# A change to a kernel

A Trainium2 kernel in raw Bass. Each change is traced through the code before it is run; then its result is given, and at the end why.

## The inputs

From the reference program:

~~~python
D_MODEL = 1024
BATCH = 1
SEQ = 256
DEPTH = 2
GRID_W = 64
CTX_LEN = 256
HEAD_DIM = 64
N_SLOTS = D_MODEL // HEAD_DIM
CONV_CH = D_MODEL // 2
CONV_W = 3
NA_HEADS = N_SLOTS // 2
NA_ROWS = 8
NA_COLS = 16
SWA_HEADS = N_SLOTS // 2
SWA_KV_HEADS = max(1, SWA_HEADS // 4)
SWA_WINDOW = 128
BLOCK = 128
DIFF_HEADS = N_SLOTS // 4
D_FF = 256 * math.ceil(8 * D_MODEL / 3 / 256)
N_EXPERTS = 8
TOP_K = 2
D_FF_EXPERT = D_FF // 2
ROPE_THETA = 10000.0
EPS = 1e-6
NEG = -1e30
N_EVEN = (DEPTH + 1) // 2
N_ODD = DEPTH // 2
NA_W = NA_HEADS * HEAD_DIM
EV_Q = 3 * CONV_CH + NA_W
EV_KV = 2 * NA_W
EV_OUT = CONV_CH + NA_W
C_Q = SWA_HEADS * HEAD_DIM
C_KV = SWA_KV_HEADS * HEAD_DIM
D_QK = DIFF_HEADS * 2 * HEAD_DIM
D_V = DIFF_HEADS * 2 * HEAD_DIM
OD_Q = C_Q + D_QK
OD_KV = 2 * C_KV + D_QK + D_V
OD_OUT = C_Q + D_V
DEPTH_2 = 1
A_HEAD_DIM = 64
A_HEADS_PER_GROUP = 4
A_GROUPS = ((128, 1), (512, 4), (2048, 16))
A_HEADS = A_HEADS_PER_GROUP * len(A_GROUPS)
B_HEADS = 8
B_NOPE = 64
def setup_inputs(seed=0):
    out = dict(first_inputs(seed))
    for name, value in second_inputs(seed + 1).items():
        if name != "x":
            out[name + "_2"] = value
    return out
def setup_inputs(seed=0):
    import zlib
    import numpy as np
    out = dict(_drawn_inputs(seed))
    spreads = {}
    factors = {'ev_q_g': 8.0,
     'ev_k_g': 8.0,
     'ev_rpb': 8.0,
     'od_cq_g': 8.0,
     'od_ck_g': 8.0,
     'od_sink': 8.0,
     'od_dq_g': 8.0,
     'od_dk_g': 5.448,
     'od_lam_q1': 3.032,
     'od_lam_k2': 5.406,
     'b_gate_2': 8.0,
     'mla_q_norm_2': 3.251,
     'od_subln_g': 3.112}
    for name, (base, spread) in spreads.items():
        noise = np.random.default_rng([zlib.crc32(name.encode()), seed]).standard_normal(out[name].shape)
        drawn = base * np.exp(spread * noise) if base else spread * noise
        out[name] = jnp.asarray(drawn.astype(out[name].dtype))
    for name, factor in factors.items():
        out[name] = (out[name] * factor).astype(out[name].dtype)
    return out
~~~

## The kernel

This version passes the check below. Parts that the changes do not touch are left out, as marked.

~~~python
import itertools
import math
from collections import Counter
from contextlib import ExitStack
import numpy as np
import concourse.bass as bass
from concourse import mybir
F32 = mybir.dt.float32
R32 = mybir.dt.float32r
U32 = mybir.dt.uint32
I32 = mybir.dt.int32
ALU = mybir.AluOpType
ACT = mybir.ActivationFunctionType
AX = mybir.AxisListType
D = 1024
# ... lines 16 to 18 left out
KT = D // 128
# ... lines 20 to 49 left out
    for name, key in (("n1a", "norm1_g"), ("n2a", "norm2_g")):
# ... lines 51 to 128 left out
        self.at, self.now, self.sems, self.counting, self.by = {}, Counter(), {}, True, {}
# ... lines 130 to 141 left out
class Due:
    def __init__(self, book, past=()):
        self.book, self.past = book, dict(past)
    def __call__(self, *events):
        if self.book.counting:
            return []
        out = {}
        for event in events:
            sem, at = self.book.at[event]
            if self.past.get(sem, 0) < at:
                self.past[sem] = out[sem] = at
        return [(self.book.sems[sem], at) for sem, at in out.items()]
    def inner(self):
        return Due(self.book, self.past)
class Weight:
    def __init__(self, name, shape, at=None, turned=False):
        self.name, self.at, self.turned = name, [(0, n) for n in shape] if at is None else at, turned
    def __getitem__(self, idx):
        idx = idx if isinstance(idx, tuple) else (idx,)
        spans, out = list(self.at), []
        for span in spans:
# ... lines 163 to 169 left out
            else:
                lo, hi, _ = want.indices(b - a)
# ... lines 172 to 183 left out
        at = [p for p in self.at if not (isinstance(p, tuple) and isinstance(p[0], tuple))]
# ... lines 185 to 192 left out
        key = w.key()
        if key not in self.start:
# ... lines 195 to 213 left out
def _build(nc, ctx, I, cst_d, scr_d, out_d, packed):
    W = {name: Weight(name, SHAPES[name]) for name in WEIGHTS}
    book = Book()
# ... lines 217 to 241 left out
    GBC, SM = E0(2048), E0(384)
    EXPO = E0(8)
    SLOT0 = E0.col
    WORK = SLOT0 + 3 * 4096
# ... lines 246 to 258 left out
    LA = Region("in", WORK)
# ... lines 260 to 267 left out
    TMa = LA.some(2, 512)
# ... lines 269 to 274 left out
    XQ = [XSa[i // 2][:, (i % 2) * 512:(i % 2 + 1) * 512] for i in range(4)]
    slot_e = [slot(WORK + n) for n in (0, 4096, 14336, 18432, 22528)]
# ... lines 277 to 305 left out
    GATE, SELM, RANK = M(16), M(16), M(16)
# ... lines 307 to 309 left out
    SHR = M(16)
    MACC = M.some(2, 1024)
# ... lines 312 to 325 left out
    QA, KA, VA = v3(S(1536), 6), v3(S(1536), 6), v3(S(1536), 2)
    QCT, KCT = v3(S.pair(1024), 4), v3(S.pair(512), 2)
# ... lines 328 to 357 left out
    class Tile:
# ... lines 359 to 365 left out
        def hi(self):
            return v3(slot_hi[self.slot][:, 0:self.k * self.n], self.k)
    TILES = []
    lent = {}
    place, bank_of, emptied = {}, {}, {}
    def bank(*key):
        return PS[bank_of[key]]
    def empties(key, *events):
        if book.counting:
            emptied.setdefault(key, []).extend(events)
# ... lines 376 to 379 left out
    SSN = [SM[:, 80 + 8 * i:88 + 8 * i] for i in range(8)]
# ... lines 381 to 405 left out
    NORM = {
        "a": dict(after="x", free=[],
                  xs=[V[:, 0:1024], V[:, 1024:2048]] + XSa, tm=TMa, out=AT4a, tiles=4, mod=[
            groups("n1a", sc1, sh1, 0), groups("n1a", sc1, sh1, 1)]),
        "f": dict(after=("o", 0), free=[("prod", "o", 0, 1, 3), ("res", ("o", 0), 1, 3)],
                  xs=XSf * 2, tm=TMf, out=AT4f, tiles=4, mod=[
            groups("n2a", sc2, sh2, 0), groups("n2a", sc2, sh2, 1)]),
        "o": dict(after=("ff2", 1), free=[("prod", "ff2", 1, 1, 3), ("res", ("ff2", 1), 1, 3)],
                  xs=XSo * 2, tm=TMo, out=AT4o, tiles=4, mod=[
            groups("n1b", sc1b, sh1b, 0), groups("n1b", sc1b, sh1b, 1)]),
        "s": dict(after="moe", free=[("moe_h", 0), ("moe_h", 1)],
                  xs=XSs, tm=TMs, out=AT2s, tiles=2, mod=[((lambda k: col("norm_mix_pre_2", k)), None, [("vt",)])]),
        "t": dict(after="mix", free=[("post", "mix", t, h) for t in range(2) for h in range(2)],
                  xs=XSt, tm=TMt, out=AT2t, tiles=2, mod=[((lambda k: col("norm_mlp_pre_2", k)), None, [("vt",)])]),
    }
    for N, w in NORM.items():
        w["out_free"] = w["tm_free"] = w["free"]
        w["xs_free"] = lambda t, N=N, w=w: w["free"] + ([("nt", N, 0, 6)] if t > 1 and w["tiles"] == 4 and N != "a" else [])
# ... lines 424 to 433 left out
    ODD_UNITS = [(k, t) for k, n in (("cq", 2), ("dq", 2), ("ckv", 4), ("dk", 4)) for t in range(n)]
# ... lines 435 to 442 left out
    def pt_free(r, ex):
        i = r * 8 + ex - 2
        return [("scat", i // 8, i % 8, 1, 1)] if i >= 0 else []
    def hd_free(r, ex, c, name):
        i = (r * 8 + ex) * 3 + c - 2
        return [(name, i // 24, i // 3 % 8, i % 3)] if i >= 0 else []
    def next_tiles(at, *events):
        n = max([place[event] for event in events], default=0)
        busy = max([i for i in range(max(n - 4, 0), n) if not TILES[i].sums], default=0)
        while at["tile"] < len(TILES):
            i, t = at["tile"], TILES[at["tile"]]
            if t.gate != at["gate"] or t.slot not in at["slots"] or i >= n + at["sums" if t.sums else "ahead"] or (t.prev is not None and t.prev >= min(n - 1, busy)):
                return
            at["tile"] += 1
            yield i, t
    def again(e, at, body):
# ... lines 459 to 461 left out
        outer, before = at["due"], Counter(book.now)
        with e.If(taken == 1):
            at.update(due=outer.inner(), gate="again")
            body(1)
            at.update(due=outer, gate="")
        with e.Else():
            for name, n in list(book.now.items()):
                if n > before[name]:
                    if before[name]:
                        e.wait_ge(book.sems.get(name), before[name])
                    e.sem_inc(book.sems.get(name), n - before[name])
# ... lines 473 to 482 left out
    class Unit:
        def __init__(self, qk, v, group, cols, first, last, n, pre, sink=None, diff=False, skew=False):
            self.qk, self.v, self.group, self.cols, self.first, self.last = qk, v, group, cols, first, last
            self.n, self.pre, self.sink, self.diff, self.skew = n, pre, sink, diff, skew
            self.total = sum(k[1] for k in qk[0][1])
    class Heads:
        def __init__(self, units, lag, p, pt, fin):
            self.units, self.lag, self.p, self.pt, self.fin = units, lag, p, pt, fin
            self.slot_of, self.held, self.sums, self.gates, self.ring = {}, {}, {}, {}, "5"
            c = 0
            for i, u in enumerate(units):
                for x in range(len(u.qk)):
                    self.slot_of[i, x] = c % len(p)
                    self.held[i, x] = c - len(p)
                    c += 1
            self.order = [(i, x) for i, u in enumerate(units) for x in range(len(u.qk))]
# ... lines 499 to 506 left out
    HEADS = {}
# ... lines 508 to 542 left out
    def l1_units():
# ... lines 544 to 557 left out
        for t in range(2):
            for h in range(4):
                qk = []
                for i in range(2):
                    r = slice(i * 64, i * 64 + 64)
                    qk.append((sub(DQ3, r, h, slice(t * 128, (t + 1) * 128)),
# ... lines 564 to 567 left out
                out.append(Unit(qk, v, 2 + t, slice(h * 128, (h + 1) * 128), h == 0, h == 3, [n, n + 1], pre,
# ... lines 569 to 571 left out
    HEADS["a1"] = Heads(l1_units(), 2, [XN[0], XN[1], XR[0], XR[1], XR[3], TC, TS], XT,
                        {**{t: (YNo[t], 4, sub(YT, slice(None), slice(0, 4)), t * 128) for t in range(2)},
                         **{2 + t: (YNo[t], 4, sub(YT, slice(None), slice(4, 8)), t * 128) for t in range(2)}})
    def dil_units():
# ... lines 576 to 578 left out
        for t in range(2):
            for h in range(12):
# ... lines 581 to 585 left out
                out.append(Unit([(q, keys)], v, (t, g // 2), slice(at, at + 64), h in (0, 8), h == 11, [t * 12 + h], pre))
        return out
    HEADS["a2"] = Heads(dil_units(), 3, Ps, PTs, {(t, 1): (YA[t], 2, OAT, t * 128) for t in range(2)})
    def mla_units():
# ... lines 590 to 592 left out
        for t in range(2):
            for h in range(8):
# ... lines 595 to 597 left out
                out.append(Unit([(q, keys)], v, t, slice(h * 64, (h + 1) * 64), h == 0, h == 7, [t * 8 + h], pre))
        return out
    HEADS["a3"] = Heads(mla_units(), 3, Ps, PTs, {t: (YBs[t], 4, OBT, t * 128) for t in range(2)})
    over = {
        "a0": dict(fresh=[("qhi", "k", 3), ("qlo", "k", 3)], masks=[], out_free=[]),
        "a1": dict(fresh=[("ht", "dk", 3), ("olo", "dk", 3), ("orot", "dk", 3)], masks=[("l1",)],
                   out_free=[("prod", "od", "dk", 3)]),
        "a2": dict(fresh=[("gate", 3, 1), *normed_lo("s", 0)], masks=[("msk2",)], out_free=[("gate", 3, 1)]),
        "a3": dict(fresh=[("pv", "a2", 23), ("latl", 1, 1)], masks=[], out_free=[("gate", 3, 1)]),
    }
# ... lines 608 to 614 stand in the diff
        u.n = [u.n]
    def fin_done(st, group):
        return [("fhi", st, group), ("flo", st, group)]
    CH = ((0, 512), (512, 512), (1024, 384))
    CONV = dict(c=512, u=1024, g=0)
    FEATS = [(nm, j) for j in range(4) for nm in "cug"]
    FILLED = [16 + (i + 1) * 80 // 28 if i < 27 else 96 for i in range(40)]
    CONV_AT = {f: min(i for i in range(-1, 40) if ([16] + FILLED)[i + 1] >= 8 * (n + 1)) for n, f in enumerate(FEATS)}
    ODD = ((0, 512, "cq"), (512, 512, "dq"), (1792, 512, "dv"), (1024, 256, "ckv"), (1280, 512, "dk"))
    def tensor_program(e):
        due = Due(book)
        state = dict(tile=0, due=due, gate="", sums=iter(()), loads=None, adds=None)
        open_slots, turn_of = [0, 1, 2] + slot_e, Counter()
        last_in, after_slot, holder = {}, {}, {}
        def done(name, *key):
            if book.counting:
                place[name, *key] = state["tile"]
            return did(name, *key)
        def use(src, k, n, gate=""):
            i = state["tile"]
            state["tile"] += 1
            if book.counting:
                s = min(state["loads"] or open_slots, key=lambda s: last_in.get(s, s - 100))
                packed.place(src)
                TILES.append(Tile(src, k, n, s, last_in.get(s), gate))
                last_in[s] = i
            t = TILES[i]
            for s, n_ in state["due"](("hi", i), ("lo", i)):
                e.wait_ge(s, n_)
            return t, t.hi(), t.lo()
        def sums(p, jj):
            l, part = MODS[p][:2]
            o = part * D + jj * 256
            i = state["tile"]
            state["tile"] += 1
            if book.counting:
                src = W["ada_w"][l, :, o:o + 256].t()
                packed.place(src)
                s = min(state["adds"] or open_slots, key=lambda s: last_in.get(s, s - 100))
                TILES.append(Tile(src, 2, 1024, s, last_in.get(s), ""))
                TILES[i].sums, TILES[i].done = (p, jj), ("msum", p, jj)
# ... lines 656 to 686 left out
        def proj(key, x, nt, K, src, n, ready, ring="8", stop=True):
            bs = [take(ring, *key, t) for t in range(nt)]
            kc = 2048 // n
            for k0 in range(0, K, kc):
                m = min(kc, K - k0)
                tile, hi, lo = use(src[k0 * 128:(k0 + m) * 128, :], m, n)
# ... lines 693 to 704 left out
                    consumed(tile, "prod", *key, nt - 1)
            return bs
        def feat(key, x, src, f0, m, ntok, ready, ring):
            tile, hi, lo = use(src[:, f0 * 128:(f0 + m) * 128], KT, m * 128)
# ... lines 709 to 720 left out
            consumed(tile, "prod", *key, (m - 1) // per)
        def convolved():
            w = W["ev_w_in"][0]
            for f in range(0, 12, 2):
                two = [(CONV[nm] + j * 128, CONV[nm] + j * 128 + 128) for nm, j in FEATS[f:f + 2]]
                tile, hi, lo = use(w.columns(*two), KT, 256)
# ... lines 727 to 736 left out
                                consumed(tile, "prod", "conv", *key)
# ... lines 738 to 741 left out
        def mod_product(p, hf, kh, ring="m"):
# ... lines 743 to 747 left out
            tile, hi, lo = use(W["ada_w"][l, kh * 512:kh * 512 + 512, at:at + 512], 4, 512)
# ... lines 749 to 765 left out
        def norm_turn(N, p):
            w = NORM[N]
            for k0 in range(0, KT, 2):
# ... lines 769 to 775 left out
                m.then_inc(*done("nt", N, p, k0))
# ... lines 777 to 832 left out
        def head_turn(key, src, n, ready, ring="8"):
# ... lines 834 to 857 left out
        state.update(sums=iter(SUMS[0:2]), loads=(0, 1), adds=(2,))
# ... lines 859 to 866 left out
        state.update(loads=None, adds=None)
# ... lines 868 to 957 left out
        def hidden(r, ex, c):
            f0, fw = CH[c]
            bs = {nm: take("8", "h" + nm, r, ex, c) for nm in ("1", "3")}
            for k0 in (0, 4):
                for nm in ("1", "3"):
                    tile, hi, lo = use(W["moe_w" + nm][0, ex, k0 * 128:(k0 + 4) * 128, f0:f0 + fw], 4, fw,
# ... lines 964 to 990 left out
        def experts(r):
            gather(r, 0)
            for ex in range(8):
# ... lines 994 to 1001 left out
                for k0 in range(0, 11, 2):
                    m_ = min(2, 11 - k0)
                    tile, hi, lo = use(W["moe_w2"][0, ex, k0 * 128:(k0 + m_) * 128, :], m_, D, "again" if r else "")
# ... lines 1005 to 1041 left out
        for n in range(4):
# ... lines 1043 to 1047 left out
            for t in range(2):
# ... lines 1049 to 1051 left out
                m.then_inc(*done("gate", n, t))
# ... lines 1053 to 1088 left out
        for k0 in range(0, 32, 2):
            tile, hi, lo = use(W["w_ff2_2"][k0 * 128:(k0 + 2) * 128, :], 2, D)
# ... lines 1091 to 1103 left out
                consumed(tile, "prod", "mlp2", 1, 1)
    def scalar_program(e):
        at = dict(tile=0, due=Due(book), gate="", ahead=2, sums=2, slots={0, 1, 2, *slot_e})
        def due(*events):
            return at["due"](*events)
        def feed(*events):
            for i, t in next_tiles(at, *events):
                if t.sums:
                    continue
                for s, n in due((f"raw{t.slot}", i)):
                    e.wait_ge(s, n)
                e.activation(t.hi(), t.raw(), ACT.Copy).then_inc(*did("hi", i))
# ... lines 1116 to 1151 left out
        def high(name, key, dst, src, *events):
            for s, n in due(*events):
                e.wait_ge(s, n)
            e.activation(dst, src, ACT.Copy).then_inc(*did(name, *key))
        def attend(st, fill=None):
            A = HEADS[st]
            for i in A.steps():
# ... lines 1159 to 1198 left out
                if A.has(j) and A.units[j].last:
                    g = A.units[j].group
                    _, nc_, dst, t0 = A.fin[g]
# ... lines 1202 to 1205 left out
        e.dma_start(VT[:, 0:sum(n for _, n in VECTORS)], I["vectors"]).then_inc(*did("vt", by=16))
# ... lines 1207 to 1220 left out
        at["ahead"] = 2
        for v, x in enumerate((I["c"], I["c_ctx"].rearrange("(o n) -> o n", o=1))):
# ... lines 1223 to 1226 left out
        def head_squares(w, t):
            feed(("prod", "l0", w, t))
            c = (4 if w == "k" else 0) + t
            for s, n in due(("prod", "l0", w, t), *([("hrd", *l0_head(c - 2))] if c > 1 else normed_lo("a", 1))):
                e.wait_ge(s, n)
            e.activation(TMa[c % 2], bank("l0", w, t), ACT.Square).then_inc(*did("hsq", w, t))
        def head_hi(w, t, dst):
            feed(("ht", w, t))
            high("qhi", (w, t), dst[0][:, :, t * 128:(t + 1) * 128], v3(XQ[t], 4), ("qsc", w, t))
        for t in range(4):
            head_squares("q", t)
        for t in range(4):
            feed(("prod", "l0", "v", t))
            if t % 2:
                for s, n in due(("prod", "l0", "v", t), ("nt", "a", 0, 6)):
                    e.wait_ge(s, n)
                e.activation(V3[:, t, :], bank("l0", "v", t), ACT.Copy).then_inc(*did("v_a", "l0", t))
                empties(("l0", "v", t), ("v_a", "l0", t))
# ... lines 1245 to 1253 left out
        def convolved(i):
            for j in range(4):
# ... lines 1256 to 1259 left out
                    e.activation(GC[:, (j % 2) * 512:(j % 2 + 1) * 512], bank("conv", "c", j), ACT.Copy).then_inc(*did("cg", j))
                    empties(("conv", "c", j), ("cg", j))
# ... lines 1262 to 1268 stand in the diff
        norm_square("f", 0)
        norm_square("f", 1)
# ... lines 1271 to 1276 left out
        at["slots"].add(slot_f)
# ... lines 1278 to 1298 left out
        for i, nm in enumerate(("od_cq_g", "od_ck_g", "od_dq_g", "od_dk_g")):
            e.dma_start(GAIN[:, i * 64:(i + 1) * 64], I[nm].broadcast_to([128, 64])).then_inc(*did("l1", "g", i, by=16))
        for i, nm in enumerate(("od_lam_q1", "od_lam_k1", "od_lam_q2", "od_lam_k2")):
# ... lines 1302 to 1436 left out
        def rope_copied(n_, t):
            feed(("ht", "s", n_, t))
            if t:
                dst = (QA if n_ < 2 else KA)[:, (n_ % 2) * 3:(n_ % 2) * 3 + 3, t * 128:(t + 1) * 128]
# ... lines 1441 to 1467 left out
        for g in range(2):
# ... lines 1469 to 1473 left out
            for t in range(2):
# ... lines 1475 to 1477 left out
                e.activation(SQs[t][:, 0:w_], bank("lat", g, t)[:, 0:w_], ACT.Square,
                             accum_out=SSN[2 * g + t][:, 0:1]).then_inc(*did("lsq", g, t))
# ... lines 1480 to 1526 left out
        def post_square(name, bk, half, junk, cols_, *events):
            for t in range(2):
                feed(*events)
                past = [("psq", name, half, 0)] if t else [("psq", name, 0, 1)] if half else []
                for s, n in due(*events, *past):
# ... lines 1532 to 1546 left out
        at["slots"].add(slot_t)
# ... lines 1548 to 1554 left out
            high("thh", (f0,), HIDt[0][:, f0:f0 + 2, :], v3(RLt[2 + c % 2], 2), ("tsq", f0))
        for k0 in range(0, 30, 2):
            feed(("mlp2p", k0))
# ... lines 1558 to 1564 stand in the diff
            at["chain"] += 1
            return did("v", at["chain"])
        def linked():
# ... lines 1568 to 1587 stand in the diff
            for s, n in due((f"raw{t.slot}", i), ("cb",), *gm_free(p)):
                e.wait_ge(s, n)
            for c in range(2):
                for v in range(nv):
                    k = 2 * jj + c
                    x = GM_OF[p][:, v * 8 + k:v * 8 + k + 1] if gate else MODT_OF[p][:, 2 * k + v:2 * k + v + 1]
                    junk = slot_sum[t.slot][:, (c * nv + v) % 2 * 1024:(c * nv + v) % 2 * 1024 + 1024]
                    m = e.scalar_tensor_tensor(out=junk, in0=slot_raw[t.slot][:, c * 1024:c * 1024 + 1024], scalar=1.0,
                                               in1=CB[:, v * D:(v + 1) * D], op0=ALU.mult, op1=ALU.mult, accum_out=x)
                    if (c, v) == (1, nv - 1):
                        m.then_inc(*did("msum", p, jj))
                    elif v == nv - 1:
# ... lines 1600 to 1606 stand in the diff
            bias = VT[:, VROW["ada_b"] + l * 48 + part * 8:VROW["ada_b"] + l * 48 + part * 8 + 8]
            for s, n in due(("msum", p, 3)):
                e.wait_ge(s, n)
            if gate:
                x, b3 = v3(GM_OF[p][:, 0:8 * nv], nv), bias.rearrange("p (o k) -> p o k", o=1).broadcast_to([128, nv, 8])
            else:
                x = MODT_OF[p].rearrange("p (k v) -> p k v", v=2)[:, :, 0:nv]
# ... lines 1614 to 1620 stand in the diff
                e.wait_ge(s, n)
            e.tensor_copy(G16[0:n_, :], bank("gt", p)[0:n_, 0:128]).then_inc(*did("gcp", p))
            empties(("gt", p), ("gcp", p))
        def low(name, key, dst, src, hi, *events):
            for s, n in due(*events):
                e.wait_ge(s, n)
            e.tensor_tensor(dst, src, hi.bitcast(F32), ALU.subtract).then_inc(*did(name, *key))
        def means(name, key, x, w_, *events):
            for s, n in due(*events):
                e.wait_ge(s, n)
            e.tensor_scalar(x, x, 1.0 / w_, EPS, ALU.mult, ALU.add).then_inc(*did(name, *key))
# ... lines 1632 to 1641 left out
        def norm_turned(N, p):
            w = NORM[N]
            sc, sh, gains = w["mod"][p]
            for k0 in range(0, KT, 2):
                feed(("nt", N, p, k0))
                c = p * 4 + k0 // 2
                if k0 % 4 == 0:
                    for s, n in due(("nt", N, p, k0), *gains, *(tm_free(N, c)), *w["tm_free"]):
                        e.wait_ge(s, n)
                    for k in (k0, k0 + 1):
                        o = slice((k - k0) * 256, (k - k0) * 256 + 256)
                        i_ = bank("nt", N, p, k0)[:, o]
                        if sh is None:
                            m = e.tensor_scalar(w["tm"][c % 3][:, o], i_, sc(k), None, ALU.mult)
                        else:
                            m = e.tensor_scalar(w["tm"][c % 3][:, o], i_, sc(k), sh(k), ALU.mult, ALU.add)
                    m.then_inc(*did("ntm_v", N, p, k0))
                    empties(("nt", N, p, k0), ("ntm_v", N, p, k0))
                if k0:
# ... lines 1661 to 1667 stand in the diff
            e.scalar_tensor_tensor(out=s3, in0=s3, scalar=1.0, in1=VT[:, VROW[name]:VROW[name] + 8], op0=ALU.add,
                                   op1=ALU.mult).then_inc(*did("gain", name, v))
        def row(p, hf):
# ... lines 1671 to 1676 left out
        def spread(p, hf):
            feed(("spread", p, hf))
            for s, n in due(("spread", p, hf)):
                e.wait_ge(s, n)
# ... lines 1681 to 1692 stand in the diff
                            ALU.mult).then_inc(*did("hn", *key))
        def divided(st, group, bk, den, nh, y, *events):
            for s, n in due(*events):
# ... lines 1696 to 1699 left out
            e.tensor_tensor(v3(y[:, 0:nh * 64], nh), v3(bk[:, 0:nh * 64], nh),
                            den.rearrange("p (h o) -> p h o", o=1).broadcast_to([128, nh, 64]),
                            ALU.mult).then_inc(*did("fy", st, group))
            empties(("o", st, group), ("fy", st, group))
        def finished(st, u, j):
            A, g = HEADS[st], u.group
            feed(("pv", st, j))
            if st in ("a0", "a3"):
                divided(st, g, bank("o", st, g), DEN[:, g * 8:g * 8 + 8], 8, A.fin[g][0], ("pv", st, j),
                        *([("fin", st, g - 2)] if g > 1 else []), *A.fresh)
            elif st == "a1" and not u.diff:
# ... lines 1711 to 1713 left out
                e.tensor_tensor(RD[:, r], SNK, NEGM[:, r], ALU.add).then_inc(*did("fw", "snk", g))
                for s, n in due(("fwe", "snk", g)):
                    e.wait_ge(s, n)
                e.tensor_tensor(DEN[:, r], DEN[:, r], RD[:, r], ALU.add).then_inc(*link())
                divided(st, g, bank("o", st, g), DEN[:, r], 8, A.fin[g][0], *([("v", at["chain"])]), ("pv", st, j))
            elif st == "a1":
                y = A.fin[g][0]
                head_norm(("fin", g), bank("o", st, g), 4, 128, XR[2], SSN[g], y, ("fin", "a1", g - 2), ("pv", st, j))
                for s, n in due(("hn", "fin", g), ("lam_u",)):
# ... lines 1723 to 1725 left out
                empties(("o", st, g), ("hn", "fin", g))
            else:
# ... lines 1728 to 1745 left out
                e.tensor_tensor(m4, WM[:, 24:28], WM[:, 28:32], ALU.add).then_inc(*link())
                for s, n in linked():
                    e.wait_ge(s, n)
                e.tensor_tensor(m4, m4, WM[:, 32:36], ALU.add).then_inc(*link())
# ... lines 1750 to 1764 left out
                e.tensor_tensor(y3, y3, t3, ALU.add).then_inc(*link())
# ... lines 1766 to 1770 left out
                e.tensor_tensor(y3, y3, t3, ALU.add).then_inc(*did("fy", st, g))
                empties(("o", st, (t, 0)), ("fy", st, g))
                empties(("o", st, (t, 1)), ("fy", st, g))
        def attend(st, fill=None):
            A = HEADS[st]
            for i in A.steps():
                if fill:
                    fill(i)
                if A.has(i):
                    u = A.units[i]
                    for x, (_, keys) in enumerate(u.qk):
# ... lines 1782 to 1786 left out
                        for _, kn, mask in keys:
                            if mask is not None and not u.skew:
                                e.tensor_tensor(b[:, o:o + kn], b[:, o:o + kn], mask, ALU.add).then_inc(*link())
# ... lines 1790 to 1829 left out
                if A.has(j) and A.units[j].last:
                    g = A.units[j].group
                    _, nc_, dst, t0 = A.fin[g]
                    feed(("fin", st, g))
                    low("flo", (st, g), dst[1][:, 0:nc_, t0:t0 + 128], v3(bank("fin", st, g)[:, 0:nc_ * 128], nc_),
                        dst[0][:, 0:nc_, t0:t0 + 128], ("fhi", st, g))
# ... lines 1836 to 1838 left out
        def gated(stage, half, t, bk, g, tmp, *events):
            for s, n in due(*events):
# ... lines 1841 to 1845 left out
        at["ahead"] = 4
# ... lines 1847 to 1851 left out
        spread(1, 1)
        at["ahead"] = 2
        gain("n1a", sc1, 0, 0, 1)
# ... lines 1855 to 1866 stand in the diff
                e.wait_ge(s, n)
            e.tensor_scalar(XQ[t], bank("ht", w, t), col("ev_q_g" if w == "q" else "ev_k_g"), 0.125 if w == "q" else 1.0,
                            ALU.mult, ALU.mult).then_inc(*did("qsc", w, t))
# ... lines 1870 to 1877 stand in the diff
                for s, n in due(("prod", "l0", "v", t), ("nt", "a", 1, 6)):
                    e.wait_ge(s, n)
                e.tensor_copy(V3[:, t, :], bank("l0", "v", t)).then_inc(*did("v_v", "l0", t))
# ... lines 1881 to 1888 stand in the diff
            l0_turned("k", t, KT3)
        def convolved(i):
            for j in range(4):
                g, cv = GC[:, (j % 2) * 512:(j % 2 + 1) * 512], CV0[j]
                if i == CONV_AT["u", j] + 1:
# ... lines 1894 to 1904 left out
                    e.scalar_tensor_tensor(out=two(cv), in0=CU3[:, :, 1:257], scalar=taps[1], in1=two(cv), op0=ALU.mult,
                                           op1=ALU.add).then_inc(*link())
                    for s, n in linked():
                        e.wait_ge(s, n)
                    e.scalar_tensor_tensor(out=two(cv), in0=CU3[:, :, 2:258], scalar=taps[2], in1=two(cv), op0=ALU.mult,
                                           op1=ALU.add).then_inc(*did("cw", j))
# ... lines 1911 to 1913 left out
                        e.wait_ge(s, n)
                    e.tensor_tensor(cv, cv, bank("conv", "g", j), ALU.mult).then_inc(*did("cv", j))
                    empties(("conv", "g", j), ("cv", j))
# ... lines 1917 to 1925 stand in the diff
                c = half * 4 + t
                gated(("o", 0), half, t, bank("o", 0, half, t),
                      GBC[:, (t // 2) * D + half * 512:(t // 2) * D + half * 512 + 512], TMPa[c % 4],
# ... lines 1929 to 1938 left out
        at["slots"].add(slot_f)
# ... lines 1940 to 1991 left out
        e.tensor_reduce(LM[:, 0:2], LP.rearrange("p (a b) -> p a b", a=2), AX.X, ALU.add).then_inc(*did("lam_s"))
# ... lines 1993 to 1999 left out
        def odd_unit(kind, t):
            b = bank("od", kind, t)
            w_, g = (128, 1) if kind == "ckv" else (512, dict(cq=0, dq=2, dk=3)[kind])
            nh, c = w_ // 64, ODD_UNITS.index((kind, t))
# ... lines 2004 to 2006 left out
            heads = lambda x: x.rearrange("p (h f) -> p h f", h=nh)
# ... lines 2008 to 2093 left out
        for t in range(2):
# ... lines 2095 to 2108 left out
            e.tensor_scalar(one(MX, 4), one(MX, 3), 1.0, None, ALU.add).then_inc(*link())
# ... lines 2110 to 2123 left out
            e.scalar_tensor_tensor(out=SELM[:, r], in0=iot, scalar=one(IX, 1), in1=SELM[:, r], op0=ALU.is_equal,
                                   op1=ALU.add).then_inc(*did("sel", t))
# ... lines 2126 to 2136 left out
        def onehots(r):
            iota = CM[:, IOTS:IOTS + 128]
            src = RANK
            if r:
                src = SHR
# ... lines 2142 to 2180 left out
        def scattered(r, ex):
            for t in range(2):
                for half in range(2):
                    feed(("scat", r, ex, t, half))
                    b, dst = bank("scat", r, ex, t, half), MACC[t][:, half * 512:half * 512 + 512]
# ... lines 2186 to 2219 left out
        for t in range(2):
# ... lines 2221 to 2225 left out
            e.tensor_tensor(h_t[t], h_t[t], MACC[t], ALU.add).then_inc(*did("moe_h", t))
# ... lines 2227 to 2230 left out
        def rotate(x0, x1, c, sn, tmp, event, *events):
# ... lines 2232 to 2240 left out
            e.tensor_tensor(x1, tmp[3], tmp[1], ALU.add).then_inc(*did(*event))
        def rope_copied(n_, t):
            feed(("ht", "s", n_, t))
            if t == 0:
                for s, n in due(("ht", "s", n_, t)):
                    e.wait_ge(s, n)
                dst = (QA if n_ < 2 else KA)[:, (n_ % 2) * 3:(n_ % 2) * 3 + 3, t * 128:(t + 1) * 128]
                e.tensor_copy(dst, v3(bank("ht", "s", n_, t)[:, 0:384], 3)).then_inc(*did("sqk_v", n_, t))
                empties(("ht", "s", n_, t), ("sqk_v", n_, t))
        def lat_turned(g, t):
# ... lines 2251 to 2259 left out
            dst = [d[:, :, t * 128:(t + 1) * 128] for d in (KCT if g else QCT)]
# ... lines 2261 to 2281 left out
        for g in range(2):
# ... lines 2283 to 2287 left out
            for t in range(2):
                b, w_, ss, c = bank("lat", g, t), 256 if g else 512, SSN[2 * g + t][:, 0:1], 8 + 2 * g + t
# ... lines 2290 to 2297 left out
                e.tensor_scalar(XRs[c % 3][:, 0:w_], b[:, 0:w_], ss, None, ALU.mult).then_inc(*did("latn", g, t))
# ... lines 2299 to 2343 left out
        for w in range(2):
            for half in range(2):
                for t in range(2):
# ... lines 2347 to 2354 left out
                    if w:
                        for s, n in due(("mwo", 1, half, t)):
                            e.wait_ge(s, n)
                        e.tensor_tensor(ga, ga, g, ALU.add).then_inc(*did("mixed", t, half))
        for t in range(2):
            for kb in range(2):
                feed(("ht", "mix", t, kb))
                dst = [x[:, kb * 4:kb * 4 + 4, t * 128:(t + 1) * 128] for x in mixT]
                low("mixl", (t, kb), dst[1], v3(bank("ht", "mix", t, kb), 4), dst[0], ("mixh", t, kb))
                empties(("ht", "mix", t, kb), ("mixl", t, kb))
        def post(name, bk, c, yo, gn, *events):
            for t in range(2):
# ... lines 2367 to 2369 left out
                e.tensor_tensor(m, SS[:, c + t * 2:c + t * 2 + 1], SS[:, c + t * 2 + 1:c + t * 2 + 2],
                                ALU.add).then_inc(*link())
                means("pms", (name, t), m, D, ("v", at["chain"]))
                for half in range(2):
# ... lines 2374 to 2381 left out
                    e.tensor_tensor(h_t[t][:, hs], h_t[t][:, hs], yo[t][:, hs],
                                    ALU.add).then_inc(*did("post", name, t, half))
# ... lines 2384 to 2390 left out
        for f0 in range(0, 32, 2):
# ... lines 2392 to 2396 left out
            dst = [x[:, f0:f0 + 2, :] for x in HIDt]
# ... lines 2398 to 2402 left out
    def gpsimd_program(e):
        at = dict(due=Due(book))
        due = at["due"]
# ... lines 2406 to 2422 left out
        def rsqrt(out, key, x, event):
            n_ = x.shape[1]
            for s, n in due(event, ("z_e",)):
                e.wait_ge(s, n)
            e.tensor_tensor(x, x, EXPO[:, 0:1].broadcast_to([128, n_]) if n_ > 1 else EXPO[:, 0:1],
                            ALU.pow).then_inc(*did(out, *key))
        def norm_rsqrt(N, t):
            rsqrt("nrs", (N, t), SS[:, t:t + 1], ("nms", N, t))
        def residual(stage, half, t, tmp):
            dst = h_t[t][:, half * 512:half * 512 + 512]
            for s, n in due(("rt", stage, half, t), *([("res", ("ff2", 0), half, t)] if stage == ("ff2", 1) else [])):
                e.wait_ge(s, n)
            e.tensor_tensor(dst, dst, tmp, ALU.add).then_inc(*did("res", stage, half, t))
# ... lines 2436 to 2442 left out
        for s, n in due(("rp1",)):
            e.wait_ge(s, n)
        e.dma_start(scr_d["bias"], RP[0:120, :]).then_inc(*did("rp2", by=16))
# ... lines 2446 to 2460 stand in the diff
                residual(("o", 0), half, t, TMPa[(half * 4 + t) % 4])
        for t in range(4):
            norm_rsqrt("f", t)
# ... lines 2464 to 2472 left out
        for c, (kind, t) in enumerate(ODD_UNITS):
            w_, g = (128, 1) if kind == "ckv" else (512, dict(cq=0, dq=2, dk=3)[kind])
            nh = w_ // 64
            rsqrt("hrs", (kind, t), SSN[c % 8][:, 0:nh], ("hms", kind, t))
            if t < 2:
                x4 = XN[c % 2][:, 0:w_].rearrange("p (h q r f) -> p h q r f", h=nh, q=2, r=2)
                t4 = XT[c % 2][:, 0:w_].rearrange("p (h q r f) -> p h q r f", h=nh, q=2, r=2)
                for s, n in due(("hn", kind, t), ("tab",)):
                    e.wait_ge(s, n)
                for r in range(2):
                    tab = TS5[:, g, t, :, r, :].rearrange("p (o q) f -> p o q f", o=1).broadcast_to([128, nh, 2, 16])
# ... lines 2484 to 2487 left out
        for g in (2, 3):
            rsqrt("hrs", ("fin", g), SSN[g][:, 0:4], ("hms", "fin", g))
        for half in range(2):
            for t in range(2):
                residual(("o", 1), half, t, HEADS["a1"].p[half * 2 + t])
        for t in range(2):
            rsqrt("mrs", (t,), SS[:, t:t + 1], ("mms", t))
        for t in range(2):
            norm_rsqrt("s", t)
        for g in range(2):
            for t in range(2):
                rsqrt("lrs", (g, t), SSN[2 * g + t][:, 0:1], ("lms", g, t))
# ... lines 2500 to 2504 left out
        for t in range(2):
            rsqrt("prs", ("mix", t), SS[:, 12 + t:13 + t], ("pms", "mix", t))
        for t in range(2):
            norm_rsqrt("t", t)
        for t in range(2):
            rsqrt("prs", ("mlp", t), SS[:, 20 + t:21 + t], ("pms", "mlp", t))
    def sync_program(e):
        at = dict(tile=0, due=Due(book), gate="")
        order, held = [], []
        for i, t in enumerate(TILES):
            held.append(i)
            if not t.sums:
                order += held[-1:] + held[:-1]
                held = []
        def load_tiles(upto):
            while at["tile"] < upto and TILES[order[at["tile"]]].gate == at["gate"]:
                i = order[at["tile"]]
                t = TILES[i]
                for s, n in at["due"](*([TILES[t.prev].done] if t.prev is not None else lent.get(t.slot, []))):
                    e.wait_ge(s, n)
                w_ = t.k * t.n
                src = bass.AP(tensor=I[t.src.name].tensor, offset=packed.place(t.src), ap=[[w_, 128], [1, w_]])
                e.dma_start(slot_raw[t.slot][:, 0:w_], src).then_inc(*did(f"raw{t.slot}", i, by=16))
                at["tile"] += 1
        load_tiles(place["prod", "l0", "q", 0] + 1)
        for s, n in at["due"](("rp2",)):
            e.wait_ge(s, n)
        for i in range(2):
            for rr in range(2):
                for h in range(8):
                    src = bass.AP(tensor=scr_d["bias"].tensor, offset=(h * 15 + 7 - 2 * i - rr) * 128,
                                  ap=[[1, 64], [128, 4], [1, 64]])
                    o = BREV[i][rr * 64:rr * 64 + 64, h * 256:h * 256 + 256].rearrange("p (j c) -> p j c", j=4)
                    e.dma_start(o, src).then_inc(*did("brev", *([] if (i, rr, h) == (1, 1, 7) else [i, rr, h]), by=16))
        load_tiles(len(TILES))
        again(e, at, lambda r: load_tiles(len(TILES)))
        load_tiles(len(TILES))
# ... lines 2542 to 2547 left out
    book.engine = "tensor"
    tensor_program(Count())
    book.engine = "sync"
    sync_program(Count())
    book.engine = "scalar"
    scalar_program(Count())
    book.engine = "vector"
    vector_program(Count())
    book.engine = "gpsimd"
    gpsimd_program(Count())
    book.start(nc, ctx)
    block = ctx.enter_context(nc.Block())
    @block.tensor
    def _(e):
        tensor_program(e)
    @block.sync
    def _(e):
        sync_program(e)
    @block.scalar
    def _(e):
        scalar_program(e)
    @block.vector
    def _(e):
        vector_program(e)
    @block.gpsimd
    def _(e):
        gpsimd_program(e)
def kernel(**inputs):
# ... lines 2576 to 2589 left out
    scr_d = {"bias": nc.dram_tensor("bias_scratch", (120, 128), F32, kind="Internal").ap(),
# ... lines 2591 to 2597 left out
~~~

## The check

Each version is built for the chip and then run in the instruction-level simulator with its race detector on. The run must end, and the outputs must be finite and agree with the reference within bounds. A version can fail by a data race, a semaphore race, a deadlock, NaN or inf, wrong values, a read of memory that it has not written, or a refusal by the build. The simulator fills memory that was never written with NaN and refuses most reads of bytes that still belong to an earlier tile. The race detector takes semaphore waits and drains, with what follows from them, as order. Queue order serves between TensorE's matmuls and transposes, except in the row-tile case below; on another engine it does not order a compute instruction's write after an earlier compute instruction's read, whatever the distance. It also counts as data races, when nothing orders them, two engines on one PSUM bank and 32-partition quadrant, reads included; two matmuls from different row tiles of one tiling mode into one bank and quadrant; and two Pool instructions in which different Q7 cores both read or both write the same 16 partitions, the cores being counted from each operand's start partition. A wait on an engine's compute instruction covers its earlier compute instructions. Most reads of SBUF or PSUM bytes last written under another tensor's name are refused, padding included.

## Change 1, to the kernel above

~~~diff
--- before.py
+++ after.py
@@ -608,7 +608,7 @@
     for st, w in over.items():
         HEADS[st].fresh, HEADS[st].masks, HEADS[st].out_free = w["fresh"], w["masks"], w["out_free"]
     for n, (p, jj) in enumerate(SUMS[2:12]):
-        HEADS["a0"].sums[n * 3] = [(p, jj)]
+        HEADS["a0"].sums[n * 5 // 2] = [(p, jj)]
     HEADS["a0"].gates = {12: 2}
     HEADS["a0"].ring = "4"
     for u in HEADS["a0"].units:
@@ -1262,7 +1262,9 @@
                 if i == CONV_AT["g", 3] + 1 + j:
                     feed(("prod", "conv", "g", 3))
                     high("chi", (j,), YC[0][:, j, :], CV0[j], ("cv", j), ("prod", "conv", "g", 3))
+        at["ahead"] = 4
         attend("a0", convolved)
+        at["ahead"] = 2
         for half in range(2):
             for t in range(4):
                 feed(("prod", "o", 0, half, t))
@@ -1558,7 +1560,7 @@
         for half in range(2):
             post_square("mlp", lambda half, t: ("mlp2", t, half), half, JK, 16, ("prod", "mlp2", 1, 1))
     def vector_program(e):
-        at = dict(tile=0, due=Due(book), gate="", chain=0, ahead=2, sums=0, slots={0, 1, 2, *slot_e}, begun=None, sum=0)
+        at = dict(tile=0, due=Due(book), gate="", chain=0, ahead=2, sums=0, slots={0, 1, 2, *slot_e}, begun=None, owed=[])
         def due(*events):
             return at["due"](*events)
         def link():
@@ -1568,20 +1570,34 @@
             return due(("v", at["chain"]))
         def feed(*events):
             n = max([place[event] for event in events], default=0)
-            pump(9 if at["sum"] <= n - 2 else 1)
             for i, t in next_tiles(at, *events):
                 if t.sums:
-                    pump(9)
-                    at["begun"], at["sum"] = summed(i, t), i
-                    if i <= n - 2:
-                        pump(9)
+                    at["owed"].append(i)
                     continue
-                for s, n in due(("hi", i)):
-                    e.wait_ge(s, n)
+                while t.prev in at["owed"]:
+                    add(9)
+                for s, m in due(("hi", i)):
+                    e.wait_ge(s, m)
                 e.tensor_tensor(t.lo(), t.raw(), t.hi().bitcast(F32), ALU.subtract).then_inc(*did("lo", i))
-        def pump(n):
-            for _ in itertools.islice(at["begun"] or (), n):
-                pass
+            while at["owed"] and wanted(at["owed"][0], n):
+                add(9)
+            if at["owed"] and at["owed"][0] < n + at["sums"]:
+                add(1)
+        def wanted(i, n):
+            j = next((j for j in range(i + 1, len(TILES)) if TILES[j].prev == i), len(TILES))
+            return j < (n if j < len(TILES) and TILES[j].sums else n + at["ahead"])
+        def add(n):
+            i = at["owed"][0]
+            if at["begun"] is None:
+                at["begun"] = summed(i, TILES[i])
+            for _ in range(n):
+                if next(at["begun"], None) is None:
+                    at["begun"] = None
+                    at["owed"].pop(0)
+                    return
+        def added(p):
+            while at["owed"] and TILES[at["owed"][0]].sums[0] <= p:
+                add(9)
         def summed(i, t):
             p, jj = t.sums
             gate, nv = MODS[p][3], vectors_of(p)
@@ -1600,7 +1616,7 @@
                         m.then_inc(*link())
                         for s, n in linked():
                             e.wait_ge(s, n)
-                    yield
+                    yield True
             if jj < 3:
                 return
             l, part = MODS[p][:2]
@@ -1614,7 +1630,7 @@
                 b3 = bias.rearrange("p (k o) -> p k o", o=1).broadcast_to([128, 8, nv])
             e.tensor_tensor(x, x, b3, ALU.add).then_inc(*did("gsum" if gate else "spr", p))
         def gate_rows(p):
-            pump(9)
+            added(p)
             n_ = 8 * MODS[p][3]
             feed(("gt", p))
             for s, n in due(("gt", p), *([("gw", past_gate(p))] if past_gate(p) else [])):
@@ -1661,7 +1677,7 @@
                     norm_lo(N, p, k0 - 2)
             norm_lo(N, p, KT - 2)
         def gain(name, sc, v, *ps):
-            pump(9)
+            added(max(ps))
             s3 = sc.rearrange("p (k v) -> p k v", v=2)[:, :, v]
             for s, n in due(("vt",), *[x for p in ps for x in spr(p)]):
                 e.wait_ge(s, n)
@@ -1681,12 +1697,18 @@
             e.tensor_copy(MODS[p][2][:, hf * 8:hf * 8 + 8], bank("spread", p, hf)[:, 0:8]).then_inc(*did("spr", p, hf))
             empties(("spread", p, hf), ("spr", p, hf))
         def head_norm(key, src, nh, hd, sq, ss, dst, *events):
+            head_means(key, nh, hd, sq, ss)
+            head_scale(key, src, nh, hd, ss, dst, *events)
+        def head_means(key, nh, hd, sq, ss):
             heads = lambda x: x.rearrange("p (h d) -> p h d", d=hd)
             ss = ss[:, 0:nh]
             for s, n in due(("hsq", *key)):
                 e.wait_ge(s, n)
             e.tensor_reduce(ss, heads(sq[:, 0:nh * hd]), AX.X, ALU.add).then_inc(*did("hrd", *key))
             means("hms", key, ss, hd, ("hrd", *key))
+        def head_scale(key, src, nh, hd, ss, dst, *events):
+            heads = lambda x: x.rearrange("p (h d) -> p h d", d=hd)
+            ss = ss[:, 0:nh]
             for s, n in due(("hrs", *key), *events):
                 e.wait_ge(s, n)
             e.tensor_tensor(heads(dst), heads(src), ss.rearrange("p (h o) -> p h o", o=1).broadcast_to([128, nh, hd]),
@@ -1855,12 +1877,16 @@
         gain("n1a", sc1, 1, 0, 1)
         for p in range(2):
             norm_turned("a", p)
-        def l0_norm(w, t):
-            feed(("prod", "l0", w, t))
-            c = (4 if w == "k" else 0) + t
-            head_norm((w, t), bank("l0", w, t), 8, 64, TMa[c % 2], SSN[c], XQ[t], ("prod", "l0", w, t),
-                      *([("qlo", "q", t)] if w == "k" else [("nt", "a", 1, 6)]))
-            empties(("l0", w, t), ("hn", w, t))
+        def l0_norms(w):
+            c = 4 if w == "k" else 0
+            for t in range(5):
+                if t < 4:
+                    feed(("prod", "l0", w, t))
+                    head_means((w, t), 8, 64, TMa[t % 2], SSN[c + t])
+                if t:
+                    head_scale((w, t - 1), bank("l0", w, t - 1), 8, 64, SSN[c + t - 1], XQ[t - 1], ("prod", "l0", w, t - 1),
+                               *([("qlo", "q", t - 1)] if w == "k" else [("nt", "a", 1, 6)]))
+                    empties(("l0", w, t - 1), ("hn", w, t - 1))
         def l0_turned(w, t, dst):
             feed(("ht", w, t))
             for s, n in due(("ht", w, t)):
@@ -1870,8 +1896,7 @@
             empties(("ht", w, t), ("qsc", w, t))
             r = slice(t * 128, (t + 1) * 128)
             low("qlo", (w, t), dst[1][:, :, r], v3(XQ[t], 4), dst[0][:, :, r], ("qhi", w, t))
-        for t in range(4):
-            l0_norm("q", t)
+        l0_norms("q")
         for t in range(4):
             feed(("prod", "l0", "v", t))
             if t % 2 == 0:
@@ -1881,8 +1906,7 @@
                 empties(("l0", "v", t), ("v_v", "l0", t))
         for t in range(4):
             l0_turned("q", t, QT3)
-        for t in range(4):
-            l0_norm("k", t)
+        l0_norms("k")
         CU3 = CUB.rearrange("p (s t) -> p s t", s=2)
         two = lambda x: x.rearrange("p (s t) -> p s t", s=2)
         for t in range(4):
@@ -1917,9 +1941,9 @@
                 if i == CONV_AT["g", 3] + 2 + j:
                     feed(("prod", "conv", "g", 3))
                     low("clo", (j,), YC[1][:, j, :], cv, YC[0][:, j, :], ("chi", j))
+        at["ahead"] = 4
         attend("a0", convolved)
-        pump(9)
-        at["sums"] = 2
+        at.update(sums=2, ahead=2)
         for half in range(2):
             for t in range(4):
                 feed(("prod", "o", 0, half, t))
@@ -2446,15 +2470,16 @@
         for s, n in due(("rp2",)):
             e.wait_ge(s, n)
         e.memset(CUB, 0.0).then_inc(*did("z_cu"))
-        for w in ("q", "k"):
-            for t in range(4):
-                rsqrt("hrs", (w, t), SSN[(4 if w == "k" else 0) + t][:, 0:8], ("hms", w, t))
+        for t in range(4):
+            rsqrt("hrs", ("q", t), SSN[t][:, 0:8], ("hms", "q", t))
         for t in range(2):
             bv = BREV[t].rearrange("p (g c) -> p g c", c=64)
             for s, n in due(("brev",), ("cst",)):
                 e.wait_ge(s, n)
             e.tensor_tensor(bv, bv, cst[:, COLM:COLM + 64].rearrange("p (o c) -> p o c", o=1).broadcast_to([128, 32, 64]),
                             ALU.add).then_inc(*did("bm", t))
+        for t in range(4):
+            rsqrt("hrs", ("k", t), SSN[4 + t][:, 0:8], ("hms", "k", t))
         gate_rows(2)
         for half in range(2):
             for t in range(4):
~~~

### Trace

1. The diff, in order:
   - `HEADS["a0"].sums` keys go from `n * 3` to `n * 5 // 2`: units 0, 2, 5, 7, 10, 12, 15, 17, 20, 22.
   - `at["ahead"]` is 4 around `attend("a0")` on Scalar, and likewise on Vector.
   - The Vector state replaces `sum` with a FIFO `owed`. `pump` becomes `wanted`, `add` and `added`, which touch the slots' raw bytes, `slot_sum` junk and the `msum` events.
   - `summed` yields True.
   - `gate_rows` and `gain` call `added`.
   - `head_norm` splits into `head_means` and `head_scale`, and `l0_norms` pipelines them over `TMa`, `SSN`, `XQ` and the l0 banks.
   - Pool computes the k powers after `bm`.

2. Generator protocol. `add(9)` loops on `next(at["begun"], None)`. For `nv` = 2 there are four yields and then the end, which gives None; five calls are fewer than nine, so the sum completes and `owed.pop(0)` runs. For `jj` = 3 the bias add runs on the closing call. After the last yield `msum` is already issued, though the index stays in `owed` for one more call; a further `add(9)` only closes it. `for s, m in due(("hi", i))` avoids overwriting `n`, which `wanted` uses afterwards. The counting pass follows the same path, since `place` and `TILES` are filled by the tensor pass first.

3. `l0_norms("q")` by hand.
   - t = 0: means q0 reads `TMa[0]`, writes `SSN[0]`.
   - t = 1: means q1 reads `TMa[1]`; scale q0 waits `hrs` q0, writes `XQ[0]`.
   - t = 4: only scale q3.

   Scalar's square q2 overwrites `TMa[0]` after `("hrd", *l0_head(c - 2))`, that is q0's reduction, issued at t = 0. Square k0 (c = 4) waits `hrd` of q2, and `TMa[t % 2]` equals the former `TMa[c % 2]` because 4 is even. No square waits on a scale, so moving scale q0 behind means q1 closes no loop.

4. Does scaling later let a bank or `XQ` be reused early? `empties(("l0", w, t - 1), ("hn", w, t - 1))` still names the reading instruction. For k, scale t − 1 waits `("qlo", "q", t - 1)`, and `qlo` itself waits `qhi`, so Scalar's and Vector's reads of `XQ` there have finished. The `SSN[c + t]` columns are distinct for all eight heads. Scale waits `hrs`, which waits `hms`, which follows `hrd`, which follows Scalar's bank read; hence the Vector and Scalar reads of one bank are ordered. This closes the collision the Trainium skill describes under PSUM.

5. Pool order. q's four powers, then `bm` 0 and 1 waiting `brev` and `cst`, then k's four. Could k's powers wait for ever? `brev` comes from the sync queue after `load_tiles(place["prod", "l0", "q", 0] + 1)` and `rp2`. Those loads need tiles only up to the first q product, and `rp2` is issued earlier on Pool. Neither needs a k norm. `hrs` is incremented by Pool alone, still q before k, so its counts stay unambiguous.

6. Deferred sums against slot reuse. Sync loads a tile only after `TILES[t.prev].done`, which for a sum is `msum`. A non-sum tile whose `prev` is owed is met by `while t.prev in at["owed"]: add(9)` before the wait on `hi`. The raw bytes and junk of a sum therefore cannot be overwritten early, however late it is added. Only progress can suffer.

7. Progress: can Vector wait on `hi(t)` while a sum it owes blocks the sync queue? The order list puts a non-sum tile ahead of the sums just before it. With sum S whose `prev` is owed sum Q, tile S + 1 loads before S, but S + 2 loads behind it. In the loop a sum is only appended; Q is forced only afterwards, by `wanted(Q, n)` with S < n. If one feed yields S, S + 1 and S + 2 while Q is owed, Vector waits for `hi` of S + 2, whose load sits behind S, which waits for Q. That is a genuine hole in form.

8. Can its conditions meet in a0? Vector has `sums=0`, so `next_tiles` returns at the first sum with i ≥ n, and `ahead` = 4 never passes a sum not yet reached. Ten sums span 23 units, beside five of the six convolution tiles. Each feed with a sum owed calls `add(1)`, and a unit gives on average more than one Vector feed (`("score", st, i, x)` and others), so roughly five calls per sum are met every two and a half units. So Q is normally done by then.

9. The start phase has `loads=(0, 1), adds=(2,)`, so the second sum's `prev` is the first. A non-sum there has a predecessor about two tiles back, and `t.prev >= min(n - 1, busy)` holds S + 2 until n passes S + 2. The hole needs n to jump over three tiles while the first sum is unfinished. Where the two sums fall is left out, so this stays open but unproven.

10. Scalar's longer reach: at n it may wait for raw n + 3, while Vector at n − 1 has not forced that slot's sum. `prev` < n − 1 requires at least five tiles of distance from n + 3, and that sum has likely had `add(1)` calls. No certain stall follows.

11. `gate_rows(2)` runs `added(2)` before its own feed. Assuming `SUMS` runs in order of p, the last p = 2 entries fall at units 0 and 2 and the gate at unit 12, so intervening feeds have put them in `owed`. `gain` uses `max(ps)`, which covers the shift part as well as the scale part. The removed `pump(9)` after `attend` leaves sums owed, but slot reuse, `gate_rows` and `gain` each force them.

12. Weighing. No new race appears: every moved write keeps its event. The riskiest change is lazy summing against in-order loading; `while t.prev in at["owed"]`, `wanted` and the per-feed `add(1)` close it for the spacings that can be followed. A deadlock is the main alternative, and it depends on lines left out. The forecast is a pass.

Verdict before the run: it passes the check (chance of passing: 71 in 100).

### Result

The version deadlocked.

~~~text
DeadlockException: Deadlock detected!
simulate(): machine quiescent with 20 timeline(s) still parked — deadlock:
  core 0 I-12447: parked on SemWait { wait: SyncWait { sync_type: semaphore, id: 154, ant_name: Some("s_mod_v"), wait_mode: sem_ge_imm, wait_value: Some(26), wait_reg: None }, receive_overhead_ns: 0 }
  core 0 I-13688: parked on SemWait { wait: SyncWait { sync_type: semaphore, id: 123, ant_name: Some("s_raw8"), wait_mode: sem_ge_imm, wait_value: Some(48), wait_reg: None }, receive_overhead_ns: 8 }
  core 0 I-16310: parked on SemWait { wait: SyncWait { sync_type: semaphore, id: 133, ant_name: Some("s_hi"), wait_mode: sem_ge_imm, wait_value: Some(29), wait_reg: None }, receive_overhead_ns: 7 }
[cut]
~~~

## Trying a fix

Step 7's hole, but likely past `a0`: `s_hi` 29 is likely Vector's fifth tile after the `o` products, `s_raw8` 48 Scalar's load, `s_mod_v` 26 Sync's `msum`. With `sums=2`, an owed sum must finish before the hi waits; the dropped drain and early `add(1)` return too.

~~~diff
--- before.py
+++ after.py
@@ -1571,7 +1571,13 @@
         def feed(*events):
             n = max([place[event] for event in events], default=0)
+            if at["sums"] and at["owed"]:
+                add(9 if at["owed"][0] <= n - 2 else 1)
             for i, t in next_tiles(at, *events):
                 if t.sums:
+                    while at["sums"] and at["owed"]:
+                        add(9)
                     at["owed"].append(i)
+                    if at["sums"] and i <= n - 2:
+                        add(9)
                     continue
                 while t.prev in at["owed"]:
@@ -1582,5 +1588,5 @@
             while at["owed"] and wanted(at["owed"][0], n):
                 add(9)
-            if at["owed"] and at["owed"][0] < n + at["sums"]:
+            if not at["sums"] and at["owed"] and at["owed"][0] < n:
                 add(1)
         def wanted(i, n):
@@ -1944,4 +1950,6 @@
         at["ahead"] = 4
         attend("a0", convolved)
+        while at["owed"]:
+            add(9)
         at.update(sums=2, ahead=2)
         for half in range(2):
~~~

After `a0` at most one sum is owed, and it finishes before a second is taken or once it is two tiles behind `n`, as in the passing version; Sync then has its `msum` before Vector waits on a later hi. The lazy adding, wider reach and split norms inside `a0` stay. The drain adds only waits for sums already met. A race in `a0` that the deadlock hid is the remaining risk, since those spacings rest partly on left-out lines. Chance of passing: 80 in 100.

The patched version passed the check.

The run confirms that finishing sums sooner after `a0` ends the deadlock; the patched version was not run on a chip. The patch cures that cycle but orders more than it needs, giving up the longer deferral after `a0`. "must finish before the hi waits" and "before Vector waits on a later hi" say too much: one sum can still be owed while Vector waits on a `hi`. What the patch ensures after `a0` is that meeting a sum finishes the one owed, so no load ahead of the awaited one waits for an owed sum. Placing the stall past `a0` was a guess at left-out lines. No run tested a hunk alone. "split norms inside `a0`" is false: `l0_norms` runs before `attend("a0", convolved)`. With `sums=0` the loop keeps the hole in form.

## Why change 1 failed

The loads form one in-order queue: `order += held[-1:] + held[:-1]`. So every load ahead of the awaited one counts, and `while t.prev in at["owed"]` looks only at the awaited tile's own predecessor, while `wanted` runs after the loop. The rule comes from the code. Before the change, `pump(9)` on meeting a sum finished the one begun, ahead of any later `hi` wait. A chip would hang too (not run): the Trainium skill's page on debugging hangs lists unsatisfiable semaphore waits as a cause.

The trace in hindsight. Step 7 found the cycle; steps 8 and 10 then argued it away by estimate, and step 9 left it open. Step 8 assumed "Q is normally done by then" from an estimate of `add(1)` calls, though a deadlock needs only one owed Q.

Step 9 said n must "jump over three tiles". With `ahead` = 2 and n = S + 1, `i >= n + at["ahead"]` first stops at S + 3, so a step of one past S reaches S + 2 whenever the predecessors of S, S + 1 and S + 2 are free. Where the predecessor of S + 2 is S − 1, as the alternation of two load slots gives if S − 1 is not a sum, `busy` holds S + 2 only until n = S + 2, not until n passes it. Step 9 considered the start phase with `loads=(0, 1)`, and step 8 considered a0 with `sums=0`. After a0, `sums=2` was left untested, and step 11 dismissed the removed `pump(9)` there. With `sums=2` a feed can take S at n = S − 1, where `wanted(Q, n)` is still false because S is not below n. A later feed can then wait for S + 2 with Q owed, so step 7's condition that one feed yields all three tiles was too narrow. The patched version, which changes the adding from the end of a0 on, passed.

Step 10 rested on the same count of `add(1)`. Step 12 then credited `while t.prev in at["owed"]`, `wanted` and `add(1)` with closing the hole, though the first checks one predecessor and the other two run only after the loop's `hi` waits.

To carry over. When work that frees a slot is deferred while loads stay in one ordered queue, check before each blocking wait every deferred item that holds any load ahead of the awaited one, not just the awaited tile's own predecessor. An estimate that the work is usually finished does not close a deadlock.
